# A change to a kernel

A Trainium2 kernel in Tile. Each change is traced through the code before it is run; then its result is given, and at the end why.

## The inputs

From the reference program:

~~~python
D_MODEL = 1024
BATCH = 1
SEQ = 1024
DEPTH = 2
MIX_W = D_MODEL
SSD_HEAD_DIM = 64
SSD_INNER = MIX_W // 2
SSD_HEADS = SSD_INNER // SSD_HEAD_DIM
SSD_GROUPS = 2
SSD_HPG = SSD_HEADS // SSD_GROUPS
SSD_STATE = 128
SSD_CONV_K = 4
SSD_CHUNK = 256
SSD_CONV_CH = SSD_INNER + 2 * SSD_GROUPS * SSD_STATE
SSD_PROJ_W = SSD_INNER + SSD_CONV_CH + SSD_HEADS
POOL_W = MIX_W // 4
POOL_WINDOWS = (2, 4, 8, 16)
POOL_GROUPS = len(POOL_WINDOWS)
POOL_CH = POOL_W // POOL_GROUPS
ATT_HEAD_DIM = 64
ATT_W = MIX_W - SSD_INNER - POOL_W
ATT_HEADS = ATT_W // ATT_HEAD_DIM
ATT_PATTERNS = ((128, 1), (512, 4), (2048, 16))
ATT_BLOCK = 128
ROT_DIM = ATT_HEAD_DIM // 4
ROPE_THETA = 500000.0
IN_W = SSD_PROJ_W + POOL_W + 3 * ATT_W
FFN_DIM = 2816
FFN_CONV_K = 3
NORM_EPS = 1e-6
kernel_name = "hybrid_ssd_pool_dilated_attn_trunk"
F32 = jnp.float32
_drawn_inputs = setup_inputs
def setup_inputs(seed: int = 0) -> dict:
    key = jax.random.key(seed)
    ks = jax.random.split(key, 24)
    nrm = lambda k, shape, scale: jax.random.normal(k, shape, F32) * scale
    dt = jnp.exp(jax.random.uniform(ks[9], (DEPTH, SSD_HEADS), F32) * (math.log(0.1) - math.log(0.001))
                 + math.log(0.001))
    return {
        "x": nrm(ks[0], (BATCH, SEQ, D_MODEL), 1.0),
        "c": nrm(ks[1], (BATCH, D_MODEL), 1.0),
        "positions": (jax.random.randint(ks[2], (BATCH, 1), 0, 1024, jnp.int32)
                      + jnp.arange(SEQ, dtype=jnp.int32)[None, :]),
        "ada_w": nrm(ks[3], (DEPTH, D_MODEL, 6 * D_MODEL), 0.5 * D_MODEL ** -0.5),
        "ada_b": nrm(ks[4], (DEPTH, 6 * D_MODEL), 0.02),
        "norm1_g": 1.0 + nrm(ks[5], (DEPTH, D_MODEL), 0.02),
        "w_in": nrm(ks[6], (DEPTH, D_MODEL, IN_W), D_MODEL ** -0.5),
        "ssd_conv_w": nrm(ks[7], (DEPTH, SSD_CONV_K, SSD_CONV_CH), SSD_CONV_K ** -0.5),
        "ssd_conv_b": nrm(ks[8], (DEPTH, SSD_CONV_CH), 0.02),
        "ssd_dt_bias": dt + jnp.log(-jnp.expm1(-dt)),
        "ssd_a_log": jnp.log(jax.random.uniform(ks[10], (DEPTH, SSD_HEADS), F32, 1.0, 16.0)),
        "ssd_d": 1.0 + nrm(ks[11], (DEPTH, SSD_HEADS), 0.02),
        "ssd_norm_g": 1.0 + nrm(ks[12], (DEPTH, SSD_INNER), 0.02),
        "pool_w": nrm(ks[13], (DEPTH, POOL_GROUPS, POOL_CH, POOL_CH), POOL_CH ** -0.5),
        "pool_scale": 1.0 + nrm(ks[14], (DEPTH, POOL_W), 0.02),
        "w_out": nrm(ks[15], (DEPTH, MIX_W, D_MODEL), MIX_W ** -0.5),
        "norm2_g": 1.0 + nrm(ks[16], (DEPTH, D_MODEL), 0.02),
        "ffn_up": nrm(ks[17], (DEPTH, D_MODEL, 2 * FFN_DIM), D_MODEL ** -0.5),
        "ffn_conv_w": nrm(ks[18], (DEPTH, FFN_CONV_K, 2 * FFN_DIM), FFN_CONV_K ** -0.5),
        "ffn_conv_b": nrm(ks[19], (DEPTH, 2 * FFN_DIM), 0.02),
        "ffn_down": nrm(ks[20], (DEPTH, FFN_DIM, D_MODEL), FFN_DIM ** -0.5),
        "final_g": 1.0 + nrm(ks[21], (D_MODEL,), 0.02),
    }
def setup_inputs(seed=0):
    import zlib
    import numpy as np
    out = dict(_drawn_inputs(seed))
    spreads = {}
    factors = {'norm1_g': 5.718,
     'ssd_conv_b': 29.745,
     'ssd_d': 64.0,
     'ssd_norm_g': 48.961,
     'pool_scale': 8.0,
     'norm2_g': 6.903,
     'ffn_conv_b': 7.22,
     'final_g': 7.428}
    for name, (base, spread) in spreads.items():
        noise = np.random.default_rng([zlib.crc32(name.encode()), seed]).standard_normal(out[name].shape)
        drawn = base * np.exp(spread * noise) if base else spread * noise
        out[name] = __import__('jax').numpy.asarray(drawn.astype(out[name].dtype))
    for name, factor in factors.items():
        out[name] = (out[name] * factor).astype(out[name].dtype)
    return out
~~~

## The kernel

This version passes the check below. Parts that the changes do not touch are left out, as marked.

~~~python
import math
from contextlib import ExitStack
import concourse.bass as bass
import concourse.tile as tile
from concourse import mybir
from concourse._compat import with_exitstack
F32 = mybir.dt.float32
F32R = mybir.dt.float32r
I32 = mybir.dt.int32
AF = mybir.ActivationFunctionType
ALU = mybir.AluOpType
PSUM = bass.MemoryType.PSUM
T = 1024
D = 1024
L = 2
EPS = 1e-6
NFF = 22
GROUPS = (4, 4, 4, 4, 2, 4)
ORDER = ("a1 A1 B0 a1 A1 C0 a3 A1 a2 A2 X0 A2 a3 A1 a1 X1 A1 a2 b1 z0 b2 s1 A1 B1 A1 b1 s1 b2 s1 A1 s1 b2 z1 "
         "s1 A1 b1 s3 b4 C1 A2 s1 A1 X3 A1 X2 A3 u0 m1 t1 A2 m1 t1 A1 t1 u1 A1 z2 p0 p1 o t1 z3 t2 x q1 t2 y "
         "q3 n1 v0 q3 n1 q1 v1")
START = "x0 x1 c0 h0 w0 S0 S1 C0 R0 R1 H0 X0 M0 c1 h1 w1 C1 H1 N1"
WP4 = 8 * 132
RING = ("ex",) * 6 + ("pm", "pt") * 2 + ("xd", "bc", "th") * 2
CUTS = ((0, 512, 1024), (0, 512, 1024), (0, 512, 768, 1024))
_COLS = [("n1g", 8), ("n2g", 8), ("adab", 48), ("cw", 32), ("cb", 8), ("sng", 4), ("psc", 2),
         ("dsk", 4), ("dtb", 8), ("alog", 8)]
_OFF = {}
# ... lines 29 to 32 left out
NPAR = _n
CH_B = (4, 8)
CH_C = (5, 9)
CH_XS = (6, 7, 10, 11)
CH_Z = (12, 13, 14, 15)
CH_U = (16, 17)
@with_exitstack
def tile_trunk(ctx, tc, xT_d, c_d, ck_d, adas_d, pos_d, par_d, pff_d, fg_d, adaw_d, win_d, wv_d, poolw_d, wout_d, up_d, down2_d, down_d,
# ... lines 41 to 45 left out
    const = ctx.enter_context(tc.tile_pool(name="const", bufs=1))
    hp = ctx.enter_context(tc.tile_pool(name="hp", bufs=16))
    iop = ctx.enter_context(tc.tile_pool(name="iop", bufs=16))
    p4p = ctx.enter_context(tc.tile_pool(name="p4p", bufs=3))
    p2p = ctx.enter_context(tc.tile_pool(name="p2p", bufs=3))
    rawp = ctx.enter_context(tc.tile_pool(name="rawp", bufs=2))
    whp = ctx.enter_context(tc.tile_pool(name="whp", bufs=4))
    wlp = ctx.enter_context(tc.tile_pool(name="wlp", bufs=4))
    smp = ctx.enter_context(tc.tile_pool(name="smp", bufs=2))
    psA = ctx.enter_context(tc.tile_pool(name="psA", bufs=2, space=PSUM))
    psB = ctx.enter_context(tc.tile_pool(name="psB", bufs=4, space=PSUM))
    drp = ctx.enter_context(tc.tile_pool(name="drp", bufs=1, space=bass.MemoryType.DRAM))
    nosync = mybir.DependencyInfo(mybir.DependencyClass.NoSync, mybir.DependencyReason.DATA)
    def after(ins, dep, info=nosync):
        if dep is not None:
            tc.add_manual_dep(ins.ins, dep.ins.name, info, reason="order of the phases")
        return ins
    def ht(name):
        return hp.tile([128, T], F32R, tag="h", name=name)
    def io(name, dt=F32):
        return iop.tile([128, T], dt, tag="io", name=name)
    def p4(name, dt=F32, n=T):
        return p4p.tile([128, WP4], dt, tag="p4", name=name)[:, 0:n]
    def p2(name, tag, bufs):
        return p2p.tile([128, 512], F32, tag=tag, name=name, bufs=bufs)
    def pa(name):
        return psA.tile([128, T], F32, tag="pa", name=name)
    def pb(name, tag):
        return psB.tile([128, 512], F32, tag=tag, name=name, bufs=2 if tag == "ps" else 1)
    def sm(name, n, tag=None, bufs=None):
        return smp.tile([128, n], F32, tag=tag or name, name=name, bufs=bufs or 1)
    HALF = (slice(0, 512), slice(512, 1024))
    PARTS = [[slice(a, b) for a, b in zip(p, p[1:])] for p in CUTS]
    ident = const.tile([128, 128], F32, name="ident")
    tri = const.tile([128, 128], F32, name="tri")
    ones = const.tile([128, 128], F32, name="ones")
    neg = const.tile([128, 512], F32, name="neg")
    crow = const.tile([128, 40], F32, name="crow")
    fg = const.tile([128, 8], F32, name="fg")
    eps = const.tile([128, 1], F32, name="eps")
    cact = const.tile([128, D], F32, name="cact")
    ccol = const.tile([128, 8], F32, name="ccol")
    par = [const.tile([128, NPAR], F32, name=f"par{l}") for l in range(L)]
    mod = [const.tile([128, 48], F32, name=f"mod{l}") for l in range(L)]
    mod2 = const.tile([128, 8], F32, name="mod2")
    acol = [const.tile([128, 16], F32, name=f"acol{l}") for l in range(L)]
# ... lines 92 to 97 left out
    def P(l, key, i=0, n=1):
        o = _OFF[key] + i
        return par[l][:, o:o + n]
# ... lines 101 to 103 left out
    def ada_col(l, j, take=None):
        for i in range(2):
            r = take("araw") if take else rawp.tile([128, 528], F32, tag="raw", name="araw")[:, 0:512]
            nc.sync.dma_start(r, adaw_d[l, j, :, HALF[i]])
            dve.scalar_tensor_tensor(r, r, 1.0, cact[:, HALF[i]], ALU.mult, ALU.mult,
                                     accum_out=mod[l][:, j:j + 1] if i == 0 else mod2[:, j % 8:j % 8 + 1])
        if j % 8 == 7:
            s = slice(j - 7, j + 1)
            dve.tensor_tensor(mod[l][:, s], mod[l][:, s], mod2, op=ALU.add)
            ada_fin(l, j // 8, 0, 8)
    def ada_fin(l, part, k, n):
        s = slice(part * 8 + k, part * 8 + k + n)
        dve.tensor_tensor(mod[l][:, s], mod[l][:, s], P(l, "adab", part * 8 + k, n), op=ALU.add)
        if part in (1, 4):
            w = (0 if part == 1 else 8) + k
            dve.scalar_tensor_tensor(acol[l][:, w:w + n], mod[l][:, s], 1.0,
                                     P(l, "n1g" if part == 1 else "n2g", k, n), ALU.add, ALU.mult)
    def wcast(raw, n):
        hi = whp.tile([128, 528], F32R, tag="wh", name="whi")
        lo = wlp.tile([128, 528], F32R, tag="wl", name="wlo")
        act.copy(hi[:, 0:n], raw)
        dve.tensor_tensor(lo[:, 0:n], raw, hi[:, 0:n].bitcast(F32), op=ALU.subtract)
        return hi, lo
    def wload(src, n):
        return [wcast(wraw(src[:, i * n:(i + 1) * n], n), n) for i in range(2)]
    def vweights(l):
        return wload(wv_d[l, 0], 528) + wload(wv_d[l, 1], 528)
    def table(dep):
        return after(nc.scalar.preload_act_table_set("natural_log_exp_and_others"), dep)
    def rstd_from(ss_ps, n, out, tmp, tab):
        after(act.activation(out, ss_ps, AF.Ln, bias=eps, scale=1.0 / n), tab)
        act.activation(out, out, AF.Exp, scale=-0.5)
        dve.scalar_tensor_tensor(tmp, out, -0.5 / n, out, ALU.mult, ALU.mult)
        dve.scalar_tensor_tensor(tmp, ss_ps, n * EPS, tmp, ALU.add, ALU.mult)
        dve.scalar_tensor_tensor(out, tmp, 1.5, out, ALU.add, ALU.mult)
    def square_add(acc, t, first, eng=dve):
        if first:
            return act.activation(acc, t, AF.Square)
        sq = p2("sq", "nh", 3)[:, 0:acc.shape[-1]]
        r = act.activation(sq, t, AF.Square)
        eng.tensor_tensor(acc, acc, sq, op=ALU.add)
        return r
    def rstd(acc, n, tab):
        w = acc.shape[-1]
        ps = pb("ssps", "pt")[:, 0:w]
        mm(ps, ones, acc, start=True, stop=True)
        rs = p2("rs", "nr", 2)[:, 0:w]
        rstd_from(ps, n, rs, acc, tab)
        return rs
    def rstd_begin(acc, n, tag, tab):
        nb = acc.shape[-1] // 128
        ps = pa("ssps")[:, 0:512] if tag == "pa" else pb("ssps", tag)
        for b in range(nb):
            mm(ps[:, b:b + 1], acc[:, b * 128:(b + 1) * 128], ones[:, 0:1], start=True, stop=True)
        r, t = sm("rcol", 4, bufs=2), sm("rtmp", 4, bufs=2)
        rstd_from(ps[:, 0:nb], n, r[:, 0:nb], t[:, 0:nb], tab)
        return ps, r, nb
    def rstd_spread(ps, r, nb):
        for b in range(nb):
            spread_last[0] = mm(ps[:, b * 128:(b + 1) * 128], r[:, b:b + 1].to_broadcast([128, 128]), ident, start=True, stop=True)
        return ps[:, 0:nb * 128]
    spread_last = [None]
    def modulate(l, which, k, hs, rs, hi, lo):
        t = p2("ht", "nh", 3)[:, 0:rs.shape[-1]]
        dve.scalar_tensor_tensor(t, x[k][:, hs], acol[l][:, which * 8 + k:which * 8 + k + 1], rs, ALU.mult, ALU.mult)
        j = (24 if which else 0) + k
        shc = mod[l][:, j:j + 1]
        act.activation(hi[k][:, hs], t, AF.Identity, bias=shc)
        dve.scalar_tensor_tensor(lo[k][:, hs], t, shc, hi[k][:, hs].bitcast(F32), ALU.add, ALU.subtract)
    def htiles(name):
        t = [(ht(f"{name}h"), ht(f"{name}l")) for _ in range(8)]
        return [a for a, _ in t], [b for _, b in t]
    def gemm(ps, w, hi, lo, s, kk):
        n = len(w)
        for i in range(n):
            (wh, wl), k = w[i], kk[i]
            mm(ps, wh, hi[k][:, s], start=i == 0, stop=False)
            mm(ps, wh, lo[k][:, s], start=False, stop=False)
            mm(ps, wl, hi[k][:, s], start=False, stop=i == n - 1)
    def cols(hi, lo, n):
        return [(hi[:, k * 128:(k + 1) * 128], lo[:, k * 128:(k + 1) * 128]) for k in range(n)]
    def chunk_w(src):
        return [w for hi, lo in wload(src, 512) for w in cols(hi, lo, 4)]
    def proj_half(w, ps, hi, lo, hf):
        gemm(ps[:, HALF[hf]], w, hi, lo, HALF[hf], range(8))
    def proj(src, hi, lo, name, begun=None):
        if begun:
            w, ps = begun
        else:
            w, ps = chunk_w(src), pa(name)
            proj_half(w, ps, hi, lo, 0)
        proj_half(w, ps, hi, lo, 1)
        return ps
    def wspare(raw, p4s):
        if p4s:
            t = p4("wkeep", F32R)
            hi, lo = t[:, 0:512], t[:, 512:1024]
        else:
            hi, lo = [p2p.tile([128, 512], F32R, tag="th", name="wkeep", bufs=2)[:] for _ in range(2)]
        act.copy(hi, raw)
        dve.tensor_tensor(lo, raw, hi.bitcast(F32), op=ALU.subtract)
        return cols(hi, lo, 4)
    def wraw(src, n):
        raw = rawp.tile([128, 528], F32, tag="raw", name="wraw")
        nc.sync.dma_start(raw[:, 0:n], src)
        return raw[:, 0:n]
# ... lines 210 to 213 left out
    def start(t):
# ... lines 215 to 217 left out
        if i == "x":
            for k in ks:
                x.append(io(f"x{k}"))
                nc.sync.dma_start(x[k], xT_d[k])
        elif i == "S":
# ... lines 223 to 229 left out
        elif i == "c":
            if n == 1:
                scr[n] = [p2("sraw", t, m) for t, m in (("nh", 3),) * 3 + (("pm", 2),) * 2 + (("pt", 2),) * 2 + (("th", 2),)]
            else:
                scr[n] = [r[:, s] for r in [io("sraw") for _ in ks] for s in HALF]
            for j, r in enumerate(scr[n]):
                nc.sync.dma_start(r, adas_d[n * 4 + j // 2, :, HALF[j % 2]])
        elif i == "h":
            shr[n] = [io("araw") for _ in ks]
            for k in ks:
                nc.sync.dma_start(shr[n][k % 4], adaw_d[0, k])
# ... lines 241 to 247 left out
        elif i == "C":
            row = pb("scrow", "ps")
            for j in range(8):
                mm(row[0:1], ccol[:, j:j + 1], scr[n][j], start=j == 0, stop=j == 7)
            rsb = p2("scr", "th", 2)
            act.copy(rsb[0:1], row[0:1])
            col = pb("sccol", "po")
            for j in range(4):
                mm(col[:, j:j + 1], rsb[0:1, j * 128:(j + 1) * 128], ones[0:1, 0:1], start=True, stop=True)
            act.copy(mod[0][:, 8 + n * 4:12 + n * 4], col[:, 0:4])
            ada_fin(0, 1, n * 4, 4)
        elif i == "R":
            if n == 0:
                rss.extend(rstd_begin(acc[:, HALF[hf]], D, ("pt", "pa")[hf], xtab) for hf in range(2))
            else:
                for hf in range(2):
# ... lines 264 to 267 left out
        elif i == "M":
            for k in ks:
                t = p4("xt")
                act.activation(t, x[k], AF.Identity, scale=acol[0][:, k:k + 1], bias=mod[0][:, k:k + 1])
                act.copy(hh[0][k], t)
                last = dve.tensor_tensor(hh[1][k], t, hh[0][k].bitcast(F32), op=ALU.subtract)
        else:
            for k in ks:
                t = p4("xt")
                shc = mod[0][:, k:k + 1]
                dve.scalar_tensor_tensor(t, x[k], acol[0][:, k:k + 1], rs, ALU.mult, ALU.mult)
                act.activation(hh[0][k], t, AF.Identity, bias=shc)
                last = dve.scalar_tensor_tensor(hh[1][k], t, shc, hh[0][k].bitcast(F32), ALU.add, ALU.subtract)
    last = xtab = None
    for t in START.split():
        start(t)
    nc.scalar.dma_start(crow, crow_d)
    posi = smp.tile([128, 64], I32, tag="dtsp", name="posi", bufs=1)
    nc.scalar.dma_start(posi, pos_d)
    trig_d = drp.tile([2, 8, 2, T], F32, name="trig_d")
    rope_d = drp.tile([128, T], F32, name="rope_d")
# ... lines 289 to 292 left out
    x_d = drp.tile([8, 128, T], F32, name="x_d")
    def rope_table(dep):
        trig = p2("trig", "pt", 2)[:, 0:192].rearrange("p (i t) -> p i t", i=3)
        ang = sm("ang", 64, tag="u1")
        kk_ = sm("angk", 64, tag="u2")
        rr = sm("angr", 64, tag="rc")
        after(dve.tensor_copy(ang, posi), last)
        dve.tensor_scalar(ang, ang, crow[:, 0:1], None, op0=ALU.mult)
        MAGIC = 1.5 * 2.0 ** 23
# ... lines 302 to 309 left out
        PI_ = 3.1415925
        dve.tensor_scalar(rr, rr, PI_, -PI_, op0=ALU.min, op1=ALU.max)
        after(act.activation(trig[:, 1, :], rr, AF.Sin), dep)
        dve.tensor_scalar(trig[:, 2, :], trig[:, 1, :], -1.0, None, op0=ALU.mult)
        dve.tensor_scalar(kk_, rr, math.pi / 2, -2 * math.pi, op0=ALU.is_gt, op1=ALU.mult)
# ... lines 315 to 319 left out
    def mixer_start(l, hi, lo, wv):
        vs = [io(f"V{i}")[:].rearrange("p (b n) -> p b n", n=256) for i in range(2)]
        return {"l": l, "h": (hi, lo), "w": wv, "V": vs, "dt": sm("dtt", 64)}
    def vproj(st, blocks, tags):
        tiles = []
        for t in tags:
# ... lines 326 to 328 left out
            else:
                tiles.append(pb("vps", t)[:, 0:264])
        hi, lo = st["h"]
        for k in range(8):
            wh, wl = st["w"][k // 2]
            o = (k % 2) * 264
            for ps, b in zip(tiles, blocks):
                hc = hi[k][:, b * 128:(b + 1) * 128]
                lc = lo[k][:, b * 128:(b + 1) * 128]
                mm(ps, hc, wh[:, o:o + 264], start=k == 0, stop=False)
                mm(ps, hc, wl[:, o:o + 264], start=False, stop=False)
                mm(ps, lc, wh[:, o:o + 264], start=False, stop=k == 7)
        for ps, b in zip(tiles, blocks):
            r = act.copy(st["V"][b // 4][:, b % 4, :], ps[:, 0:256])
            dve.tensor_tensor(st["dt"][:, b * 8:b * 8 + 8], ps[:, 256:264], P(st["l"], "dtb", 0, 8), op=ALU.add)
        return r
    def layer(l, hi, lo, end, st):
# ... lines 346 to 350 left out
        def qkproj(ch):
            ps = proj(win_d[l, ch], hi, lo, f"qk{ch}", st.get(ch))
            q = io(f"qk{ch}")
            act.copy(q, ps)
            qk[ch] = q
        def rope(j):
            R = p4("R")
            at = [(qk[2 * j + i][48:80], 32 * i) for i in range(2)]
            for t, p in at:
                nc.gpsimd.dma_start(R[p:p + 32], t)
                for i in range(2):
                    nc.gpsimd.dma_start(R[64 + p + i:96 + p:2], t[1 - i::2])
            dve.tensor_tensor(R, R, rt, op=ALU.mult)
            dve.tensor_tensor(R[0:64], R[0:64], R[64:128], op=ALU.add)
            for t, p in at:
                nc.gpsimd.dma_start(t, R[p:p + 32])
        if l == 0:
            st = mixer_start(l, hi, lo, wv0)
            rope_table(vproj(st, range(8), ("pa", "pa", "ps", "ps", "pt", "po")))
        rt = io("rt")
        if l == 0:
            for i in range(2):
# ... lines 373 to 380 left out
        if l > 0:
            vproj(st, range(4, 8), ("ps", "ps", "pt", "po"))
        Vr, dtt = st["V"], st["dt"]
        rope(0)
# ... lines 385 to 387 left out
        VX = io("VX")
        vx = VX[:].rearrange("p (r n) -> p r n", r=4)
        v_d = drp.tile([T, 256], F32, name=f"v_d{l}")
# ... lines 391 to 395 left out
        def vdiag(j):
            VY = io("VY")
            vy = VY[:].rearrange("p (i r n) -> p i r n", i=2, r=4)
            for hh in range(2):
                pr = slice(64 * hh, 64 * hh + 64)
                nc.gpsimd.memset(vy[pr, :, :, 64 - 64 * hh:128 - 64 * hh], 0.0)
                for i in range(2):
                    src = v_d[512 * i * (1 - hh):512 * i * (1 - hh) + 256].rearrange("(q r) n -> q r n", r=4)
                    c = (2 * j + hh) * 64
                    nc.scalar.dma_start(vy[pr, i, :, 64 * hh:64 * hh + 64], src[:, :, c:c + 64])
            return vy
# ... lines 407 to 420 left out
        na = sm("na", 8)
        after(act.activation(na, P(l, "alog", 0, 8), AF.Exp), e)
        da = sm("da", 64, tag="rc")
        dve.scalar_tensor_tensor(da[:].rearrange("p (b h) -> p b h", h=8), dtsp[:].rearrange("p (b h) -> p b h", h=8),
                                 -1.0, na[:].unsqueeze(1).to_broadcast([128, 8, 8]), ALU.mult, ALU.mult)
        aps = pb("acsps", "pt")
        mm(aps[:, 0:64], tri, da, start=True, stop=True)
        mm(aps[:, 64:128], ones, da, start=True, stop=True)
        acs = sm("acs", 64)
        dve.tensor_copy(acs, aps[:, 0:64])
# ... lines 431 to 436 left out
        acs_d = drp.tile([8, 2, 512], F32, name=f"acs_d{l}")
        for hf in range(2):
            tp = pb("acsTp", "pt")
            for c in range(4):
                nc.tensor.transpose(tp[0:8, c * 128:c * 128 + 128], acs3[:, hf * 4 + c, :], ident)
            at = p2("acsT", "th", 2)
            act.copy(at[0:8], tp[0:8])
            nc.gpsimd.dma_start(acs_d[hf * 4:hf * 4 + 4].rearrange("c g (h t) -> (g h) c t", h=4),
# ... lines 445 to 448 left out
        def stack(j):
            q, k = qk[2 * j], qk[2 * j + 1]
            qq = [io(f"qq{h}", F32R) for h in range(2)]
            kk = [io(f"kk{h}", F32R) for h in range(2)]
            ql = [io(f"ql{h}", F32R) for h in range(2)]
            rows = (slice(0, 64), slice(64, 128))
            for h in range(2):
# ... lines 456 to 463 left out
        def softmax(S, spans, stats, P):
            nm = sm("nm", 4, bufs=3)
            for c, (a, b, m, mx, ls) in enumerate(spans):
                dve.tensor_tensor_reduce(P[:, a:b], S[:, a:b], neg[:, m:m + b - a], 1.0, -3e38, ALU.add, ALU.max, mx)
            nv = nm[:, 0:len(spans)]
            dve.tensor_scalar(nv if len(stats.shape) == 2 else nv.rearrange("p (t h) -> p t h", h=2), stats, -0.125, None,
                              op0=ALU.mult)
            for c, (a, b, m, mx, ls) in enumerate(spans):
                act.activation(P[:, a:b], P[:, a:b], AF.Exp, bias=nm[:, c:c + 1], scale=0.125, accum_out=ls)
        def attention(j):
            qq, kk, ql = stack(j)
            vy = vdiag(j)
            OF, OT, OL = p4("OF", n=WP4), p4("OT", n=WP4), p4("OL", n=WP4)
# ... lines 477 to 482 left out
            for r in range(4):
                S = pb("S", "ps")
                P = p2("P", "pm", 2)
                spans = []
                for t, (o, n) in enumerate(((0, 64), (128, 192))):
                    for hh in range(2):
                        a = o + n * hh
                        mm(S[:, a:a + n], qc[hh][:, t, r, :], kc[hh][:, r, 0:n], start=True, stop=False)
                        mm(S[:, a:a + n], lc[hh][:, t, r, :], kc[hh][:, r, 0:n], start=False, stop=True)
                        spans.append((a, a + n, 256 + 64 * t, of[:, r, t, 128 + hh:129 + hh], of[:, r, t, 130 + hh:131 + hh]))
                softmax(S, spans, of[:, r, :, 128:130], P)
                tp = pb("PTp", "pt")
                for c, b in enumerate((0, 256, 128, 384)):
                    nc.tensor.transpose(tp[:, c * 128:c * 128 + 128], P[:, b:b + 128], ident)
                PT = p2("PT", "pt", 2)
                act.copy(PT, tp)
                O = pb("O", "po")
                mm(O[:, 0:128], PT[:, 0:128], vy[:, 0, r, :], start=True, stop=True)
                mm(O[:, 128:256], PT[:, 128:256], vy[:, 1, r, :], start=True, stop=False)
                for hh in range(2):
                    c = (2 * j + hh) * 64
                    mm(O[:, 128 + 64 * hh:192 + 64 * hh], PT[:, 256 + 128 * hh:384 + 128 * hh], vx[:, r, c:c + 64],
                       start=False, stop=hh == 1)
                act.copy(of[:, r, :, 0:128], O[:, 0:256].rearrange("p (t c) -> p t c", t=2))
                yield
            o_d = drp.tile([T, 132], F32, name=f"o_d{l}{j}")
# ... lines 509 to 511 left out
            for i in range(8):
                k0, n = max(i - 1, 0) * 128, min(i + 1, 2) * 128
                qs = slice(i * 128, i * 128 + 128)
                S = pb("S", "ps")
                P = p2("P", "pm", 2)
                spans = []
                for hh in range(2):
                    a = n * hh
                    mm(S[:, a:a + n], qq[hh][:, qs], kk[hh][:, k0:k0 + n], start=True, stop=False)
                    mm(S[:, a:a + n], ql[hh][:, qs], kk[hh][:, k0:k0 + n], start=False, stop=True)
                    spans.append((a, a + n, 256 - n, ol[:, i, 128 + hh:129 + hh], ol[:, i, 130 + hh:131 + hh]))
                softmax(S, spans, ol[:, i, 128:130], P)
                tp = pb("PTp", "pt")
                for c in range(2 * n // 128):
                    nc.tensor.transpose(tp[:, c * 128:c * 128 + 128], P[:, c * 128:c * 128 + 128], ident)
                PT = p2("PT", "pt", 2)
                act.copy(PT[:, 0:2 * n], tp[:, 0:2 * n])
                O = pb("O", "po")
# ... lines 530 to 538 left out
            M = sm("M", 16).rearrange("p (b h) -> p b h", h=2)
            W = sm("W", 32).rearrange("p (i b h) -> p i b h", i=2, h=2)
            Z = sm("Z", 32).rearrange("p (i b h) -> p i b h", i=2, h=2)
# ... lines 542 to 550 left out
            for i, o in enumerate(parts):
                dve.tensor_tensor(W[:, i], W[:, i], M, op=ALU.mult)
                ov = o[:, :, 0:128].rearrange("p b (h e) -> p b h e", h=2)
                dve.tensor_tensor(ov, ov, W[:, i].unsqueeze(3).to_broadcast([128, 8, 2, 64]), op=ALU.mult)
            oT[j] = io(f"oT{j}")
            for hf in range(2):
                bs = slice(4 * hf, 4 * hf + 4)
                dve.tensor_tensor(ol[:, bs, 0:128], ol[:, bs, 0:128], ot[:, bs, 0:128], op=ALU.add)
                tp = pb("oTp", "pt")
                for b in range(4):
                    nc.tensor.transpose(tp[:, b * 128:(b + 1) * 128], ol[:, 4 * hf + b, 0:128], ident)
                act.copy(oT[j][:, HALF[hf]], tp)
        def convsilu(ch, cc, name):
            ps = proj(win_d[l, ch], hi, lo, name)
            acc = io(name)
            act.activation(acc, ps, AF.Identity, bias=cwh[:, 32 + cc:33 + cc], scale=cwh[:, 24 + cc:25 + cc])
            for s in (1, 2, 3):
                w = cwh[:, (3 - s) * 8 + cc:(3 - s) * 8 + cc + 1]
                dve.scalar_tensor_tensor(acc[:, s:T], ps[:, 0:T - s], w, acc[:, s:T], ALU.mult, ALU.add)
            for hf in range(2):
                th = p2("th", "th", 2)
                act.activation(th, acc[:, HALF[hf]], AF.Tanh)
                dve.scalar_tensor_tensor(acc[:, HALF[hf]], th, 1.0, acc[:, HALF[hf]], ALU.add, ALU.mult)
            return acc
        def zsilu(j):
            ps = proj(win_d[l, CH_Z[j]], hi, lo, f"z{j}")
            z = io(f"z{j}")
            for hf in range(2):
                hs = HALF[hf]
                th = p2("th", "th", 2)
                act.activation(th, ps[:, hs], AF.Tanh, scale=0.5)
                dve.scalar_tensor_tensor(z[:, hs], th, 1.0, ps[:, hs], ALU.add, ALU.mult)
            return z
        def ssd_chunk(g, c, Bt, Ct, xs, H):
            cs = slice(c * 128, (c + 1) * 128)
            h4 = slice(g * 4, g * 4 + 4)
            pr = pb("pr", "ps")
            mm(pr[:, 0:128], Bt[:, cs], Ct[:, cs], start=True, stop=True)
            nc.tensor.transpose(pr[:, 128:256], Bt[:, cs], ident)
            for j in range(2):
                nc.tensor.transpose(pr[:, 256 + j * 128:384 + j * 128], xs[j][:, cs], ident)
            cb = smp.tile([128, 256], F32, tag="cb", name="cb", bufs=2)
            dve.tensor_tensor(cb[:, 0:128], pr[:, 0:128], tri, op=ALU.mult)
            act.copy(cb[:, 128:256], pr[:, 128:256])
            xd = smp.tile([128, 2, 4, 64], F32, tag="xd", name="xd", bufs=2)
            p4h = pr[:, 256:512].rearrange("p (h e) -> p h e", h=4)
            dve.tensor_tensor(xd[:, 0], p4h, dt3[:, c, h4].unsqueeze(2).to_broadcast([128, 4, 64]), op=ALU.mult)
            bc = smp.tile([128, 512], F32, tag="bc", name="bc", bufs=2)
            nc.gpsimd.dma_start(bc, acs_d[c, g:g + 1].to_broadcast([128, 512]))
            bc4 = bc[:].rearrange("p (j h n) -> p j h n", j=2, h=2)
            E = p2("E", "nr", 2)
            E3 = E[:, 0:256].rearrange("p (j n) -> p j n", j=2)
            Lm = p2("Lm", "nh", 3)
            L3 = Lm[:].rearrange("p (h n) -> p h n", h=4)
            for h in range(4):
                act.activation(L3[:, h], bc[:, h * 128:(h + 1) * 128], AF.Relu, scale=-1.0,
                               bias=acs[:, c * 8 + g * 4 + h:c * 8 + g * 4 + h + 1])
            if c > 0:
                for hh in range(2):
# ... lines 610 to 614 left out
            if c < 7:
                dve.tensor_tensor(xd[:, 1], xd[:, 0], ds3[:, c, h4].unsqueeze(2).to_broadcast([128, 4, 64]), op=ALU.mult)
                st = pb("st", "pt")
                mm(st[:, 0:256], cb[:, 128:256], xd[:, 1].rearrange("p h e -> p (h e)"), start=True, stop=True)
                Hn = smp.tile([128, 256], F32, tag="H", name=f"H{g}", bufs=2)
                if c == 0:
                    act.copy(Hn, st[:, 0:256])
                else:
# ... lines 623 to 625 left out
                    dve.tensor_tensor(Hn, Hn, st[:, 0:256], op=ALU.add)
            Yp = pb("Yp", "po")
            for h in range(4):
                p0 = 64 * (h % 2)
                mm(Yp[p0:p0 + 64, (h // 2) * 128:(h // 2) * 128 + 128], xd[:, 0, h, :],
                             Lm[:, h * 128:(h + 1) * 128], start=True, stop=True)
            if c > 0:
                for j in range(2):
                    mm(Yp[:, 256 + j * 128:384 + j * 128], H[:, j * 128:(j + 1) * 128], Ct[:, cs], start=True, stop=True)
            yo = Yp[:, 0:256]
            if c > 0:
# ... lines 637 to 643 left out
        def ssd_norm(g):
            Y = xs[2 * g:2 * g + 2]
            for j in range(2):
                dve.scalar_tensor_tensor(Y[j], Y[j], 0.5, z[g * 2 + j], ALU.mult, ALU.mult)
            for hf in range(2):
                hs = HALF[hf]
                acc = p2("acc", "nr", 2)[:]
                for j in range(2):
                    sq = square_add(acc, Y[j][:, hs], j == 0)
# ... lines 653 to 655 left out
                yield
        def split(src, h_, l_, halves=(0, 1)):
            for hf in halves:
                act.copy(h_[:, HALF[hf]], src[:, HALF[hf]])
                dve.tensor_tensor(l_[:, HALF[hf]], src[:, HALF[hf]], h_[:, HALF[hf]].bitcast(F32), op=ALU.subtract)
            return h_, l_
        def pool_in(cc):
            ps = proj(win_d[l, CH_U[cc]], hi, lo, f"u{cc}")
            u = io(f"u{cc}")
            act.copy(u, ps)
            return u
        def pool(cc, u):
# ... lines 668 to 670 left out
            def dbl(src, w, p0):
                o = p4("ps1")
                act.copy(o[p0:128, 0:w], src[p0:128, 0:w])
                dve.tensor_tensor(o[p0:128, w:T], src[p0:128, w:T], src[p0:128, 0:T - w], op=ALU.add)
                return o
# ... lines 676 to 681 left out
            for gi, (r, p0) in enumerate(res):
# ... lines 683 to 689 left out
                dve.tensor_tensor(pd[pp, 0:16], e[pp], u[pp, 0:16], op=ALU.subtract)
            h_, l_ = ht("plh"), ht("pll")
            pw = p2("pw", "th", 2)[:, 0:128]
            nc.scalar.dma_start(pw, poolw_d[l, cc])
            for hf in range(2):
                pp_ = pb("plp", "pt")
                mm(pp_, pw, pd[:, HALF[hf]], start=True, stop=True)
                sc = P(l, "psc", cc)
                act.activation(h_[:, HALF[hf]], pp_, AF.Identity, scale=sc)
                dve.scalar_tensor_tensor(l_[:, HALF[hf]], pp_, sc, h_[:, HALF[hf]].bitcast(F32), ALU.mult, ALU.subtract)
            return h_, l_
        todo = [p * 8 + k for p in (2, 4, 3) for k in range(8)] if l == 0 else []
        oT = [None, None]
        Bt, Ct, xs, z, us = [None] * 2, [None] * 2, [None] * 4, [None] * 4, [None] * 2
        def ssd(g):
            H = None
            for c in range(8):
                H = ssd_chunk(g, c, Bt[g], Ct[g], xs[2 * g:2 * g + 2], H)
                yield
        def project(t):
            g, i = int(t[1]), t[0]
            if i == "B":
                Bt[g] = convsilu(CH_B[g], 4 + g, f"B{g}")
            elif i == "C":
                Ct[g] = convsilu(CH_C[g], 6 + g, f"C{g}")
            elif i == "X":
                xs[g] = convsilu(CH_XS[g], g, f"xs{g}")
            elif i == "z":
                z[g] = zsilu(g)
            else:
                us[g] = pool_in(g)
        def take(it, n):
            for _ in range(n):
                next(it, None)
        steps = {"a": attention(0), "b": attention(1), "s": ssd(0), "t": ssd(1), "m": ssd_norm(0), "n": ssd_norm(1)}
        pl, x = [], []
        for t in ORDER.split():
# ... lines 727 to 734 left out
            elif t == "x":
                for k in range(8):
                    x.append(io(f"xx{l}_{k}"))
                    nc.scalar.dma_start(x[k], x_src[k])
            elif t[0] == "p":
# ... lines 740 to 743 left out
            elif t == "y":
                yh = [io("yh", F32R) for _ in range(4)]
                yl = [io("yl", F32R) for _ in range(2)] + [ht("yl") for _ in range(2)]
                for j in range(2):
                    split(xs[j], yh[j], yl[j])
# ... lines 749 to 752 left out
    def ffn(l, ys, end):
        nonlocal x
        xf_d = drp.tile([8, 128, T], F32, name=f"xf_d{l}")
        act_d = [drp.tile([128, T], F32, name=f"act_d{l}_{f}") for f in range(NFF)]
        H0, H1 = HALF
        dsh = sm("dsh", 4)
        dve.tensor_tensor(dsh, mod[l][:, 28:32], mod[l][:, 24:28], op=ALU.subtract)
        acol2 = lambda k: acol[l][:, 8 + k:9 + k]
        sh2 = lambda k: mod[l][:, 24 + k:25 + k]
        ops = {n: [None] * 4 for n in ("B11", "B21", "B22", "T1", "T2", "T3", "T4")}
        ring = [0]
        def wr(name, dt=F32):
            ring[0] += 1
            t = RING[(ring[0] - 1) % len(RING)]
            return (smp if t in ("xd", "bc") else p2p).tile([128, 512], dt, tag=t, name=name, bufs=RING.count(t))[:]
        def both(t):
            return t[:, H0], t[:, H1]
        def store(k, hs):
            nc.scalar.dma_start(xf_d[k, :, hs], x[k][:, hs])
        def first_half(k, hs, rs):
            t = x[k][:, hs]
            dve.scalar_tensor_tensor(t, t, acol2(k), rs, ALU.mult, ALU.mult)
            n = "B11" if k < 4 else "B21"
            h_, l_ = ops[n][k % 4] = both(ht(n))
            act.activation(h_, t, AF.Identity, bias=sh2(k))
            dve.scalar_tensor_tensor(l_, t, sh2(k), h_.bitcast(F32), ALU.add, ALU.subtract)
        def hl(h_, l_, raw):
            act.copy(h_, raw)
            dve.tensor_tensor(l_, raw, h_.bitcast(F32), op=ALU.subtract)
        def others(rs):
            for k in range(8):
                t = x[k][:, H1]
                dve.scalar_tensor_tensor(t, t, acol2(k), rs, ALU.mult, ALU.mult)
                if k < 4:
                    nc.gpsimd.tensor_tensor(x[k][:, H0], t, x[k][:, H0], op=ALU.subtract)
            t2 = [r[:, h] for r in (p4("T2"), p4("T2")) for h in HALF]
            for j in range(4):
                dve.scalar_tensor_tensor(t2[j], x[j + 4][:, H1], sh2(j + 4), x[j][:, H0], ALU.add, ALU.subtract)
                h24, l24 = ht("T24h"), ht("T24l")
                ops["T2"][j], ops["T4"][j] = zip(both(h24), both(l24))
                hl(*ops["T2"][j], t2[j])
            yield "T2"
            for j in range(4):
                h13, l13 = io("T13h", F32R), io("T13l", F32R)
                ops["T1"][j], ops["T3"][j] = zip(both(h13), both(l13))
                hl(*ops["T1"][j], x[j][:, H0])
            yield "T1"
            for j in range(4):
                t12 = x[j][:, H1]
                dve.scalar_tensor_tensor(t12, x[j + 4][:, H1], dsh[:, j:j + 1], t12, ALU.add, ALU.subtract)
                hl(*ops["T3"][j], t12)
            yield "T3"
            for j in range(4):
                t21 = x[j + 4][:, H0]
                dve.scalar_tensor_tensor(t21, t21, sh2(j + 4), t2[j], ALU.add, ALU.subtract)
                hl(*ops["T4"][j], t21)
            yield "T4"
            for j in range(4):
                t22 = x[j + 4][:, H1]
                h_, l_ = ops["B22"][j] = both(io("B22", F32R))
                act.activation(h_, t22, AF.Identity, bias=sh2(j + 4))
                dve.scalar_tensor_tensor(l_, t22, sh2(j + 4), h_.bitcast(F32), ALU.add, ALU.subtract)
            yield "B22"
        steps, made = [], {"B11", "B21"}
        def second_half(hs, rs):
            steps.append(others(rs))
        def product(ps, raw, name, first, dep=None, w=None):
            while name not in made:
                made.add(next(steps[0]))
            wh, wl = w or wcast(raw, 512)
            for k in range(4):
                c = slice(k * 128, k * 128 + 128)
                h_, l_ = ops[name][k]
                after(mm(ps, wh[:, c], h_, start=first and k == 0, stop=False, skip_group_check=not first), dep)
                mm(ps, wh[:, c], l_, start=False, stop=False, skip_group_check=not first)
                mm(ps, wl[:, c], h_, start=False, stop=k == 3, skip_group_check=not first)
        pas = []
        def chain(f):
            if f % 2 == 0:
                pas.append(pa("px"))
            return pas[-1][:, HALF[f % 2]]
        units = {}
        class Unit:
            pass
        def up_w(name, c, i):
            t = wr(name)
            nc.sync.dma_start(t, up_d[l, c, :, HALF[i]])
            return t
        FIRST = ((0, 0), (0, 1), (1, 0), (1, 1), (2, 0), (3, 0), (2, 1))
        def begin():
            for i, (f, second) in enumerate(FIRST):
                raw, w = wraw(up_d[l, f, :, HALF[second]], 512), None
                if i > 3:
                    w = wr("wkeep", F32R), wr("wkeep", F32R)
                    hl(*w, raw)
                if not second:
                    units.setdefault(f, Unit()).X = chain(f)
                    product(units[f].X, raw, "B11", True, spread_last[0] if i == 3 else None, w)
                else:
                    units[f].V1 = pb("pv", ("ps", "ps", "po")[f])
                    product(units[f].V1, raw, "B21", True, spread_last[0] if i == 3 else None, w)
        def prepare(f):
            u = units.setdefault(f, Unit())
            begun = any(g == f for g, _ in FIRST)
            op = nc.gpsimd.tensor_tensor
            u.A11, u.S3, u.A22 = up_w("A11", f, 0), up_w("A21", NFF + f, 0), up_w("A22", NFF + f, 1)
            u.S1 = wr("S1")
            u.S2 = u.A11 if begun else wr("S2")
            op(u.S1, u.S3, u.A22, op=ALU.add)
            op(u.S3, u.A11, u.S3, op=ALU.subtract)
            op(u.S2, u.S1, u.A11, op=ALU.subtract)
            u.A12 = up_w("A12", f, 1)
            u.S4 = u.A12 if (f, 1) in FIRST else wr("S4")
            op(u.S4, u.A12, u.S2, op=ALU.subtract)
        def evict(t, ps):
            with tc.high_priority():
                act.copy(t, ps)
            return t
        def add(t, ps, s):
            with tc.high_priority():
                dve.tensor_tensor(t, ps, s, op=ALU.add)
        def unit(f):
            if f:
                p = units[f - 1]
            if f < NFF:
                if f > 1:
                    prepare(f)
                u = units[f]
                begun = hasattr(u, "X")
                if not begun:
                    u.X = chain(f)
                    product(u.X, u.A11, "B11", True)
                s1 = evict(p2("s1", "nh", 3), u.X)
            if f:
                product(p.X, p.A22, "T4", False)
                evict(p.U[:, H0], p.X)
            if f < NFF:
                product(u.X, u.S2, "T2", False)
                u.U2 = evict(p2("U2", "nr", 2), u.X)
            last = f == NFF - 1
            if last:
                u.V1 = pb("pv", ("ps", "po")[f % 2])
                product(u.V1, u.A12, "B21", True)
            if f:
                product(p.V, p.S4, "B22", False)
                add(p.G[:, H1], p.V, p.U2)
            if f > 1:
                finish(f - 2)
            if f == NFF:
                return
            u.V = pb("pv", ("pt", "ps", "ps", "pt")[f] if f < 4 else ("ps", "pt")[f % 2])
            if f == 0:
                product(u.V, u.S1, "T1", True)
            product(u.X, u.S3, "T3", False)
            U3 = evict(p2("U3", "nh", 3), u.X)
            if not hasattr(u, "V1"):
                u.V1 = pb("pv", ("ps", "po")[f % 2])
                product(u.V1, u.A12, "B21", True)
            u.G, u.U = io("G"), io("U")
            add(u.G[:, H0], u.V1, s1)
            if f:
                product(u.V, u.S1, "T1", True)
            add(u.U[:, H1], u.V, U3)
        def conv(t, cc, name):
            acc = p4(name)
            act.activation(acc, t, AF.Identity, bias=pff[:, 132 + cc:133 + cc], scale=pff[:, 88 + cc:89 + cc])
            for s in (1, 2):
                dve.scalar_tensor_tensor(acc[:, s:T], t[:, 0:T - s], pff[:, (2 - s) * 44 + cc:(2 - s) * 44 + cc + 1],
                                         acc[:, s:T], ALU.mult, ALU.add)
            return acc
        pff = sm("pff", 176)
        nc.scalar.dma_start(pff, pff_d[l])
        prepare(0)
        prepare(1)
        accum_last(wout_d[l, 1], ys, 16, l, None, PARTS[0], first_half, begin, second_half, store)
        todo = [(0, 40 + k) for k in range(8)] + [(1, p * 8 + k) for p in (1, 0, 2, 4, 3, 5) for k in range(8)] if l == 0 else []
        def ada(n, take=None):
            for _ in range(n):
                if todo:
                    ada_col(*todo.pop(0), take)
        def acts(fs, pool):
            out = []
            for f in fs:
                h_, l_ = pool("ah"), pool("al")
                for hs in HALF:
                    raw = wr("raw")
                    nc.sync.dma_start(raw, act_d[f][:, hs])
                    act.copy(h_[:, hs], raw)
                    dve.tensor_tensor(l_[:, hs], raw, h_[:, hs].bitcast(F32), op=ALU.subtract)
                out.append((h_, l_))
            return out
        si = None
        def finish(f):
            nonlocal si
            p = units.pop(f)
            g = conv(p.G, f, "fg")
            u = conv(p.U, NFF + f, "fu")
            si = act.activation(g, g, AF.Silu)
            dve.tensor_tensor(g, g, u, op=ALU.mult)
            nc.sync.dma_start(act_d[f], g)
        for f in range(NFF + 1):
            if f == NFF:
                m0 = acts(range(GROUPS[0]), ht)
            unit(f)
            if f > 6 and f % 2:
                ada(1)
        finish(NFF - 1)
        x = []
        for k in range(8):
            x.append(io(f"xd{l}_{k}"))
            nc.scalar.dma_start(x[k], xf_d[k])
        f0 = 0
        for g, n in enumerate(GROUPS):
            fs = range(f0, f0 + n)
            f0 += n
            if g == len(GROUPS) - 1:
                accum_last(down_d[l, g - 1], acts(fs, lambda m: io(m, F32R)), 40, l, si, *end)
            else:
                m = acts(fs, ht) if g else m0
# ... lines 972 to 974 left out
    def accum(ps, n, hs, gcol, l):
        dve.scalar_tensor_tensor(x[n][:, hs], ps, mod[l][:, gcol + n:gcol + n + 1], x[n][:, hs],
                                 ALU.mult, ALU.add)
    def acc_ps():
        cnt_[0] += 1
        return pb("dn", ("ps", "ps", "po")[cnt_[0] % 3])
    def wquad(src, n, kept, m=4):
        raw = wraw(src[n], m * 128)
        return wspare(raw, n < 7) if kept and n > 3 else cols(*wcast(raw, m * 128), m)
    def accum_group(src, m, gcol, l):
        mh, ml = zip(*m)
        for n in range(8):
            w = wquad(src, n, False, len(m))
            ps = pa("dq")
            for hs in HALF:
                gemm(ps[:, hs], w, mh, ml, hs, range(len(m)))
            dve.scalar_tensor_tensor(x[n], ps, mod[l][:, gcol + n:gcol + n + 1], x[n], ALU.mult, ALU.add)
            yield
    def accum_last(src, m, gcol, l, dep, parts, then, early, rest=None, store=None):
        mh, ml = zip(*m)
        tab = table(dep)
        w, done = [], None
        for hs in parts:
            acc = p2("acc", "nr", 2)[:, 0:hs.stop - hs.start]
            for n in range(8):
                if not done:
                    w.append(wquad(src, n, True))
                elif early:
                    then(n, *done)
# ... lines 1004 to 1008 left out
                square_add(acc, x[n][:, hs], n == 0, nc.gpsimd if rest and n < 7 else dve)
                if done and not early:
                    then(n, *done)
            done = hs, rstd_spread(*rstd_begin(acc, D, "pt", tab))
        if early:
            early()
# ... lines 1015 to 1019 left out
    def final(k, hs, rs):
        t = x[k][:, hs]
        dve.scalar_tensor_tensor(t, t, fg[:, k:k + 1], rs, ALU.mult, ALU.mult)
        nc.sync.dma_start(out_d[k, :, hs], t)
    st = {}
    for l in range(L):
        if l + 1 < L:
            nxt, nst = [], {}
            def mod1(k, hs, rs):
                if not nxt:
                    nxt.extend(htiles("h1"))
                modulate(l + 1, 0, k, hs, rs, *nxt)
            def first_mixer():
                n = l + 1
                nst.update(mixer_start(n, *nxt, vweights(n)))
                vproj(nst, range(4), ("pa", "pa"))
                for ch in range(2):
                    w = [c for i in range(2) for c in wspare(wraw(win_d[n, ch, :, HALF[i]], 512), ch + i < 2)]
                    nst[ch] = (w, pa("qk0"))
                    proj_half(*nst[ch], *nxt, 0)
                for k in range(8):
                    nc.scalar.dma_start(x_d[k], x[k])
# ... lines 1042 to 1045 left out
_OUT = "out_dram"
# ... lines 1047 to 1071 left out
def layout(i):
# ... lines 1073 to 1080 left out
    o["pos"] = con(np.tile(a["positions"].reshape(16, 64), (8, 1)))
    def col(v, n):
        return v.reshape(n, 128).T
# ... lines 1084 to 1123 left out
def kernel(**inputs):
    import concourse.bacc as _bacc
    from concourse.bass_utils import run_bass_kernel_spmd as _run
    nc = _bacc.Bacc("TRN2", target_bir_lowering=False, num_devices=1, dynamic_dma_scratch_size=4096)
    arrays, args = {}, []
    for name, v in layout(inputs).items():
        arrays[f"in_{name}"] = v
        args.append(nc.dram_tensor(f"in_{name}", v.shape, mybir.dt.from_np(v.dtype), kind="ExternalInput").ap())
    args.append(nc.dram_tensor(_OUT, (8, 128, T), F32, kind="ExternalOutput").ap())
# ... lines 1133 to 1138 left out
~~~

## The check

Each version is built for the chip and then run in the instruction-level simulator with its race detector on. The run must end, and the outputs must be finite and agree with the reference within bounds. A version can fail by a data race, a semaphore race, a deadlock, NaN or inf, wrong values, a read of memory that it has not written, or a refusal by the build. The simulator fills memory that was never written with NaN and refuses most reads of bytes that still belong to an earlier tile. Tile gives a tile its slot at its first write; tiles of one tag take their slots in the order in which the code first writes them, while other ready work may be reordered; a deadlock over slots is found when the kernel is built. The race detector takes semaphore waits and drains, with what follows from them, as order. Queue order serves between TensorE's matmuls and transposes, except in the row-tile case below; on another engine it does not order a compute instruction's write after an earlier compute instruction's read, whatever the distance. It also counts as data races, when nothing orders them, two engines on one PSUM bank and 32-partition quadrant, reads included; two matmuls from different row tiles of one tiling mode into one bank and quadrant; and two Pool instructions in which different Q7 cores both read or both write the same 16 partitions, the cores being counted from each operand's start partition. A wait on an engine's compute instruction covers its earlier compute instructions. Most reads of SBUF or PSUM bytes last written under another tensor's name are refused, padding included.

## Change 1, to the kernel above

~~~diff
--- before.py
+++ after.py
@@ -802,6 +802,7 @@
                 dve.scalar_tensor_tensor(t12, x[j + 4][:, H1], dsh[:, j:j + 1], t12, ALU.add, ALU.subtract)
                 hl(*ops["T3"][j], t12)
             yield "T3"
+            b22 = [io("B22", F32R) for _ in range(4)]
             for j in range(4):
                 t21 = x[j + 4][:, H0]
                 dve.scalar_tensor_tensor(t21, t21, sh2(j + 4), t2[j], ALU.add, ALU.subtract)
@@ -809,16 +810,19 @@
             yield "T4"
             for j in range(4):
                 t22 = x[j + 4][:, H1]
-                h_, l_ = ops["B22"][j] = both(io("B22", F32R))
-                act.activation(h_, t22, AF.Identity, bias=sh2(j + 4))
+                h_, l_ = ops["B22"][j] = both(b22[j])
+                b22_last[0] = act.activation(h_, t22, AF.Identity, bias=sh2(j + 4))
                 dve.scalar_tensor_tensor(l_, t22, sh2(j + 4), h_.bitcast(F32), ALU.add, ALU.subtract)
             yield "B22"
+        b22_last = [None]
         steps, made = [], {"B11", "B21"}
         def second_half(hs, rs):
             steps.append(others(rs))
-        def product(ps, raw, name, first, dep=None, w=None):
+        def ready(name):
             while name not in made:
                 made.add(next(steps[0]))
+        def product(ps, raw, name, first, dep=None, w=None):
+            ready(name)
             wh, wl = w or wcast(raw, 512)
             for k in range(4):
                 c = slice(k * 128, k * 128 + 128)
@@ -868,51 +872,78 @@
             with tc.high_priority():
                 act.copy(t, ps)
             return t
-        def add(t, ps, s):
+        def add(t, ps, s, dep=None):
             with tc.high_priority():
-                dve.tensor_tensor(t, ps, s, op=ALU.add)
-        def unit(f):
-            if f:
-                p = units[f - 1]
-            if f < NFF:
-                if f > 1:
-                    prepare(f)
-                u = units[f]
-                begun = hasattr(u, "X")
-                if not begun:
-                    u.X = chain(f)
-                    product(u.X, u.A11, "B11", True)
-                s1 = evict(p2("s1", "nh", 3), u.X)
-            if f:
-                product(p.X, p.A22, "T4", False)
-                evict(p.U[:, H0], p.X)
-            if f < NFF:
-                product(u.X, u.S2, "T2", False)
-                u.U2 = evict(p2("U2", "nr", 2), u.X)
-            last = f == NFF - 1
-            if last:
-                u.V1 = pb("pv", ("ps", "po")[f % 2])
-                product(u.V1, u.A12, "B21", True)
-            if f:
-                product(p.V, p.S4, "B22", False)
-                add(p.G[:, H1], p.V, p.U2)
-            if f > 1:
-                finish(f - 2)
-            if f == NFF:
-                return
-            u.V = pb("pv", ("pt", "ps", "ps", "pt")[f] if f < 4 else ("ps", "pt")[f % 2])
-            if f == 0:
-                product(u.V, u.S1, "T1", True)
+                after(dve.tensor_tensor(t, ps, s, op=ALU.add), dep)
+        def p1(f):
+            u = units[f]
+            if not hasattr(u, "X"):
+                u.X = chain(f)
+                product(u.X, u.A11, "B11", True)
+            u.s1 = evict(p2("s1", "nh", 3), u.X)
+        def p6(f):
+            u = units[f]
+            product(u.X, u.S2, "T2", False)
+            u.U2 = evict(p2("U2", "nr", 2), u.X)
+        def p7(f):
+            u = units[f]
             product(u.X, u.S3, "T3", False)
-            U3 = evict(p2("U3", "nh", 3), u.X)
+            u.U3 = evict(p2("U3", "nh", 3), u.X)
+        def p4_(f):
+            u = units[f]
+            product(u.X, u.A22, "T4", False)
+            evict(u.U[:, H0], u.X)
+        def p2_(f):
+            u = units[f]
             if not hasattr(u, "V1"):
                 u.V1 = pb("pv", ("ps", "po")[f % 2])
                 product(u.V1, u.A12, "B21", True)
+        def p5(f):
+            u = units[f]
+            u.V = pb("pv", ("pt", "ps", "ps", "pt")[f] if f < 4 else ("ps", "pt")[f % 2])
+            product(u.V, u.S1, "T1", True)
+            if f == 1:
+                ready("B22")
             u.G, u.U = io("G"), io("U")
-            add(u.G[:, H0], u.V1, s1)
-            if f:
-                product(u.V, u.S1, "T1", True)
-            add(u.U[:, H1], u.V, U3)
+            add(u.G[:, H0], u.V1, u.s1, b22_last[0] if f == 1 else None)
+        def p5_end(f):
+            u = units[f]
+            add(u.U[:, H1], u.V, u.U3, b22_last[0] if f == 1 else None)
+        def p3(f):
+            u = units[f]
+            product(u.V, u.S4, "B22", False)
+            add(u.G[:, H1], u.V, u.U2)
+        def unit(f):
+            if f == 0:
+                for g in (0, 1):
+                    p1(g)
+                    p6(g)
+                p5(0)
+                p7(0)
+                p5_end(0)
+                return
+            if f == 1:
+                p7(1)
+                p4_(0)
+                p5(1)
+                p5_end(1)
+                p3(0)
+                return
+            if f < NFF:
+                prepare(f)
+                p1(f)
+            p4_(f - 1)
+            if f < NFF:
+                p6(f)
+            if f == NFF - 1:
+                p2_(f)
+            p3(f - 1)
+            finish(f - 2)
+            if f < NFF:
+                p7(f)
+                p2_(f)
+                p5(f)
+                p5_end(f)
         def conv(t, cc, name):
             acc = p4(name)
             act.activation(acc, t, AF.Identity, bias=pff[:, 132 + cc:133 + cc], scale=pff[:, 88 + cc:89 + cc])
~~~

### Trace

1. Hunks in order.
 - `others`: four `io("B22", F32R)` handles are made after `yield "T3"`; the B22 stage writes `b22[j]` and stores its activation in `b22_last[0]`. Tag io, 16 slots.
 - `b22_last = [None]`; the stage loop of `product` moves into `ready(name)`.
 - `add` gains `dep`, passed through `after`.
 - `unit` is split into p1, p6, p7, p4_, p2_, p5, p5_end, p3. Units 0 and 1 get a new order; later units keep nearly the old one. Touched: tags nh (3), nr (2), io (16), wh/wl (4 each), PSUM pa (2), ps (2), pt (1), po (1), and the ring of raw tiles.

2. Names. `p4_` and `p2_` do not shadow the helpers `p4` and `p2`, which `conv` and `evict(p2(...))` still need. `b22_last` is bound after the generator's definition but before `steps[0]` is advanced. In p5(1), `ready("B22")` runs before `b22_last[0]` is read, so it holds an instruction. `after` returns at once when `dep` is None.

3. Arithmetic. For every f, X must be seen as P1, then +T2, +T3, +T4, with evictions s1, U2, U3 and U[:, H0].
 - f=0: p1(0), p6(0), p7(0), p4_(0).
 - f=1: p1(1) and p6(1) in unit(0), p7(1) in unit(1), p4_(1) in unit(2).
 - f=10: p1, p6, p7 in unit(10), p4_ in unit(11).
 - f=21: p4_(21) in unit(22).
 The sequence is the old one. V must be read for `u.U[:, H1]` before B22 is added. p5_end(0) precedes p3(0); p5_end(1) precedes p3(1), which is in unit(2); later, p5_end(f) ends unit(f) and p3(f) is in unit(f+1). The T1 product starts V's group in all cases, and B22 continues it without start. V has a bank to itself, and X(0) and X(1) are the two 2 KiB banks of one pa tile, so no start clears another group's bits; the Trainium skill's PSUM page confines a clear to one bank. Values are unchanged.

4. Operand stages. `made` starts with B11, B21. p6(0) asks T2, p5(0) asks T1, p7(0) asks T3, p4_(0) asks T4, p5(1) asks B22: exactly the generator's yield order T2, T1, T3, T4, B22. No product reads an operand before it is made, and p3(0) finds B22 made. StopIteration cannot arise.

5. PSUM slots. Begun: X(0..3) on both pa tiles, V1(0) and V1(1) on ps, V1(2) on po.
 - V(0) on pt: the slot held the spread rs of the second half, read only in the T2 stage, which p6(0) has traced. Free.
 - V(1) on ps needs V1(0), released by the G0 H0 add.
 - V(2) on ps needs V1(1), released by the G1 add in p5(1).
 - V(3) on pt needs V(0), released by p3(0). V1(3) on po needs V1(2), released in p5(2).
 - f=4: V1(4) then V(4), both ps, after p3(1) and p3(2). V(5) on pt after p3(3).
 - chain(4) needs pa tile 0, last read by p4_(1) in unit(2).
 - f=21: `p2_(f)` runs before p3(20) on po, whose V1(19) is gone; the second `p2_` call is stopped by `hasattr`.
 No wait points forward.

6. nh and nr. nh in order: s1(0), s1(1), U3(0), U3(1). U3(1) needs s1(0), freed by the G0 add, traced earlier. s1(2) comes next, after the G1 add or U3(0). nr: U2(0), U2(1) fill both; U2(2) is in p6(2), after p3(0) released U2(0). U2(3) is after p3(1). Closed, provided the G0 add itself can run.

7. Can the G0 add run? io at p5(0): x is 8 tiles, the T1 stage writes 8 T13 tiles, total 16, so the pool is full. Old code wrote G0 after the T3 stage, which holds the last reads of x[0..3]. Now `add(u.G[:, H0], ...)` precedes p7(0), so G0's slot comes from releases traced later. Is that a cycle? The T3 stage runs `t12` in place on x[j][:, H1], reads x[j+4][:, H1] and `dsh`, and `hl` writes the H1 halves of the T13 tiles already owned. It takes no new slot and reads neither G0, V(0) nor s1. Its inputs come from the T2 stage. So those Vector and Scalar instructions are ready while the add waits, and ready work may be placed ahead of a blocked instruction. After them x[0..3] are freed, G0 and U0 take two. High priority on the add does not make it ready. The next io tile first written in code is U0, after G0, so tag order is kept too.

8. Remaining io traffic. With G0 and U0: T13 8 + x[4..7] 4 + 2 = 14. B22[0] and B22[1] take the last two. After B22[0]'s activation and subtraction x[4] is free (its H0 half was finished in the T4 stage), so B22[2] follows; x[5] gives B22[3]; x[6] and x[7] give G1 and U1. Total 8+4+4 = 16. G2 and U2 come after finish(0) in unit(2). The early handles take nothing, since a slot is given at first write, and their creation order matches the write order.

9. Manual dependencies. The G1 and U1 adds wait in the schedule on the last B22 activation. That one needs B22[3]'s slot and x[7], neither behind G1 or U1. No cycle. The edge is NoSync, but nothing reads data through it; the data edges (V1, s1, V, U3) are tracked from tile accesses.

10. Could the weight casts close a loop? wh and wl hold 4 products in order: T2(0), T2(1), T1(0), T3(0), T3(1), T4(0), T1(1), B22(0). T1(0) needs V(0) and the T1 stage. T3(0) needs the T3 stage, which needs no weights. T3(1) follows only U2(1)'s eviction of X(1). T4(0) waits for U3(0)'s eviction, whose third nh slot is free. T1(1) needs V1(0) released by the G0 add, which step 7 shows comes free without any later product. No product waits on a later one.

11. Raw ring. prepare(0) and prepare(1) take 10 tiles and the kept weights 6, a full 16. prepare(2) takes five ex tiles; A11, S1, S3, A22, A12 of unit 0 are used in p6, p5, p7, p4_, p3 of f=0, all traced by the end of unit(1). prepare(3) takes ex, pm, pt, pm, pt, xd; the pm pair ends in p7(1) and p5(1), the pt pair in p4_(1) and p3(1), in unit(2). At the start of unit(f), f≥2, only A22 and S4 of f-1 remain in use, as in the old order. `acts` before unit(22) sees B11 and B21 finished.

12. Weighing. No changed value, no unwritten read, no new operand kind, and all semaphores come from tracked accesses. The riskiest new access is the first write of G0 with the io pool full; it is closed by `hl(*ops["T3"][j], t12)`, the last reader of x[j], which needs nothing from G0. Lines of `accum_last` are left out; the visible `second_half` and `begin` hooks are unchanged. Forecast: it passes, the residual doubt being a slot deadlock at G0.

Verdict before the run: it passes the check (chance of passing: 83 in 100).

### Result

The version passed the check.

## Why change 1 passed

A near version deadlocked:

~~~text
DeadlockException: Deadlock detected!
Tile pff_13347 (needed by I-13348, InstDMACopy from kernel.py::950) is waiting for a slot of tag 'pff' (without tag= or offset=, a tile's tag is its name) of pool 'smp' (bufs=1); all of that tag's slots are held by pff_3913.
Tile B22_4627 (needed by I-4681, InstActivation from kernel.py::814) is waiting for a slot of tag 'io' of pool 'iop' (bufs=16); all of that tag's slots are held by G_4575, G_4677, T13h_4543, T13h_4547, T13h_4551, T13h_4555, T13l_4544, T13l_4548, T13l_4552, T13l_4556, U_4576, U_4678, xx0_4_3494, xx0_5_3496, xx0_6_3498, xx0_7_3500.
[cut]
~~~

From that version to this one:

~~~diff
--- before.py
+++ after.py
@@ -812,13 +812,16 @@
                 t22 = x[j + 4][:, H1]
                 h_, l_ = ops["B22"][j] = both(b22[j])
-                act.activation(h_, t22, AF.Identity, bias=sh2(j + 4))
+                b22_last[0] = act.activation(h_, t22, AF.Identity, bias=sh2(j + 4))
                 dve.scalar_tensor_tensor(l_, t22, sh2(j + 4), h_.bitcast(F32), ALU.add, ALU.subtract)
             yield "B22"
+        b22_last = [None]
         steps, made = [], {"B11", "B21"}
         def second_half(hs, rs):
             steps.append(others(rs))
-        def product(ps, raw, name, first, dep=None, w=None):
+        def ready(name):
             while name not in made:
                 made.add(next(steps[0]))
+        def product(ps, raw, name, first, dep=None, w=None):
+            ready(name)
             wh, wl = w or wcast(raw, 512)
             for k in range(4):
@@ -870,7 +873,7 @@
                 act.copy(t, ps)
             return t
-        def add(t, ps, s):
+        def add(t, ps, s, dep=None):
             with tc.high_priority():
-                dve.tensor_tensor(t, ps, s, op=ALU.add)
+                after(dve.tensor_tensor(t, ps, s, op=ALU.add), dep)
         def p1(f):
             u = units[f]
@@ -900,9 +903,11 @@
             u.V = pb("pv", ("pt", "ps", "ps", "pt")[f] if f < 4 else ("ps", "pt")[f % 2])
             product(u.V, u.S1, "T1", True)
+            if f == 1:
+                ready("B22")
             u.G, u.U = io("G"), io("U")
-            add(u.G[:, H0], u.V1, u.s1)
+            add(u.G[:, H0], u.V1, u.s1, b22_last[0] if f == 1 else None)
         def p5_end(f):
             u = units[f]
-            add(u.U[:, H1], u.V, u.U3)
+            add(u.U[:, H1], u.V, u.U3, b22_last[0] if f == 1 else None)
         def p3(f):
             u = units[f]
~~~

The place most likely to break is the full `io` pool (16 slots) around unit 1. After the T3 stage frees `x[0..3]`, T13 holds 8, `x[4..7]` holds 4, and G0 and U0 hold 2. Two slots are left.

The near version first wrote G1 and U1 in p5(1) and p5_end(1), and pulled the B22 stage only through `product(u.V, u.S4, "B22", False)` in p3(0). Its message lists exactly G_4575, U_4576, G_4677, U_4678, eight T13 tiles and xx0_4 to xx0_7: 16. B22_4627 waits. `x[4..7]` are freed only by the B22 stage, and G0, T13 and G1/U1 also have later uses, so nothing is released. The early handles `b22 = [...]` reserve nothing. The `pff` line is likely a consequence.

Here `ready("B22")` stands before both adds of unit 1, so the B22 writes come first in the code. The edge to `b22_last[0]` also holds the high-priority adds behind the last B22 activation. B22[0] and B22[1] take the two slots. `x[4]` and `x[5]` give B22[2] and B22[3], and `x[6]` and `x[7]` give G1 and U1.

The deciding rule, from the check's text, is a slot at first write, in code order within a tag. Whether `ready` alone would do is not run.

On a chip. No chip run of this version is shown, and a pass in the simulator leaves that open.

The trace in hindsight. The forecast was right. Step 8 decided it: its count 8+4+4 = 16 (T13, B22, and G and U of units 0 and 1) has B22 ahead of G1 and U1; with the order reversed, the near version's message shows `x[4..7]` still in the four places that B22 needs. Step 9 adds that the new edges close no cycle. Step 12 ranked G0 as the riskiest write, while the near run breaks at the first write of B22, with G1 and U1 in the last two slots. Step 7's doubt about G0 is settled by the pass: the T3 stage, traced later, can run while the G0 add waits. Step 5, on the spread in `pt`, leans on `accum_last`, which is partly left out.

To carry over. When units are reordered over a full slot pool, list each tile's first write in code order and check that a stage which frees slots only after taking new ones gets its slots before long-lived tiles of the same tag take the last ones. Handles created early reserve nothing.
